# A change to a kernel

A Trainium2 kernel in Tile. Each change is traced through the code before it is run; then its result is given, and at the end why.

## The inputs

From the reference program:

~~~python
D_MODEL = 1024
BATCH = 1
SEQ = 1024
DEPTH = 1
GRID_W = 64
CTX_LEN = 256
D_MIX = D_MODEL
SSD_WIDTH = D_MIX // 2
SSD_HEADDIM = 64
SSD_HEADS = SSD_WIDTH // SSD_HEADDIM
SSD_GROUPS = 2
HEADS_PER_GROUP = SSD_HEADS // SSD_GROUPS
SSD_STATE = 128
SSD_CONV = 3
SSD_CHUNK = 128
XBC_WIDTH = SSD_WIDTH + 2 * SSD_GROUPS * SSD_STATE
FNET_WIDTH = D_MIX // 4
FNET_GROUPS = 4
FNET_GDIM = FNET_WIDTH // FNET_GROUPS
POOL_WINDOWS = (2, 4, 8, 16)
POOL_WIDTH = D_MIX // 4
POOL_GDIM = POOL_WIDTH // len(POOL_WINDOWS)
D_FF = 256 * ((8 * D_MODEL // 3 + 255) // 256)
FFN_CONV = 3
OFF_Z = 0
OFF_XBC = OFF_Z + SSD_WIDTH
OFF_DT = OFF_XBC + XBC_WIDTH
OFF_FNET = OFF_DT + 2 * SSD_HEADS
OFF_POOL = OFF_FNET + FNET_WIDTH
N_IN = OFF_POOL + POOL_WIDTH
ALPHA = (2.0 * DEPTH) ** 0.25
BETA = (8.0 * DEPTH) ** -0.25
EPS = 1e-6
kernel_name = "hybrid_ssd_fourier_pool_convffn_prefix"
~~~

The reference program's inputs, by name, type and shape:

~~~text
x: float32 [1, 1024, 1024]
c: float32 [1, 1024]
ctx: float32 [1, 256, 1024]
c_ctx: float32 [1024]
w_ada: float32 [1, 1024, 6144]
b_ada: float32 [1, 6144]
w_in: float32 [1, 1024, 2064]
ssd_conv_w: float32 [1, 3, 1024]
ssd_conv_b: float32 [1, 1024]
ssd_dt_bias: float32 [1, 2, 8]
ssd_a_log: float32 [1, 2, 8]
ssd_d: float32 [1, 8]
ssd_norm_w: float32 [1, 512]
fnet_w: float32 [1, 4, 64, 64]
pool_w: float32 [1, 4, 64, 64]
pool_scale: float32 [1, 256]
w_out: float32 [1, 1024, 1024]
ln1_g: float32 [1, 1024]
ln1_b: float32 [1, 1024]
ffn_w_up: float32 [1, 1024, 5632]
ffn_conv_w: float32 [1, 3, 3, 5632]
ffn_conv_b: float32 [1, 5632]
ffn_w_down: float32 [1, 2816, 1024]
ln2_g: float32 [1, 1024]
ln2_b: float32 [1, 1024]
~~~

## The kernel

This version passes the check below. Parts that the changes do not touch are left out, as marked.

~~~python
import math
from contextlib import ExitStack
import concourse.bass as bass
import concourse.tile as tile
from concourse import mybir
from concourse._compat import with_exitstack
F32 = mybir.dt.float32
F32R = mybir.dt.float32r
AF = mybir.ActivationFunctionType
ALU = mybir.AluOpType
PSUM = bass.MemoryType.PSUM
P = 128
D = 1024
T = 1024
NT = T // P
KD = D // P
NCTX = 256
DFF = 2816
NPAIR = DFF // P
ALPHA = 2.0 ** 0.25
EPS = 1e-6
def rev_ap(t, hi, n):
    a = t[:, hi : hi + 1]
    return bass.AP(a.tensor, a.offset, [list(a.ap[0]), [-1, n]])
# ... lines 25 to 30 left out
):
    nc = tc.nc
    V, S, G, TE = nc.vector, nc.scalar, nc.gpsimd, nc.tensor
# ... lines 34 to 36 left out
    cp = ctx.enter_context(tc.tile_pool(name="cp", bufs=1))
    hp = ctx.enter_context(tc.tile_pool(name="hp", bufs=1))
    psx = [None, None, None]
    def open_psum(na, nb):
        if psx[0] is not None:
            psx[0].close()
        psx[:] = ExitStack(), na, nb
        psx.append(psx[0].enter_context(tc.tile_pool(name=f"ps{na}", bufs=1, space=PSUM, reuse_waits="tile")))
    open_psum(3, 2)
    sm = ctx.enter_context(tc.tile_pool(name="sm", bufs=2))
    qp = ctx.enter_context(tc.tile_pool(name="qp", bufs=1))
    slx = ExitStack()
    sl = slx.enter_context(tc.tile_pool(name="sl", bufs=1))
    def psa(name):
        return psx[-1].tile([P, 1024], F32, tag="A", name=name, bufs=psx[1])
    def psb(name):
        return psx[-1].tile([P, 512], F32, tag="B", name=name, bufs=psx[2])
    def qt(tag, name, shape=(P, 1024), dt=F32):
        return qp.tile(list(shape), dt, tag=tag, name=name)
    rings = {"raw": ("wr0", "wr1"), "W": ("W0", "W1"), "EM": ("EM0", "EM1"), "wp": ("w0", "w1")}
    rings["EU"] = ("EM0", "q12", "EM1", "q13")
    turn = {}
    def ring(key, name, shape=(P, 1024), dt=F32):
        i = turn[key] = turn.get(key, -1) + 1
        return qt(rings[key][i % len(rings[key])], name, shape, dt)
    def half(tag, name, shape=(P, 512), dt=F32):
        return sl.tile(list(shape), dt, tag=tag, name=name, bufs=2)
    xr = {}
    def load_x(t):
        xr[t] = qt(f"q{t}", f"xr{t}")
        nc.sync.dma_start(xr[t], x[t * P : (t + 1) * P, :])
    load_x(0)
    mat = cp.tile([P, 4, P], F32, name="mat")
    nc.sync.dma_start(mat, k_mat)
    ident, tri_f, tri_b, ones = mat[:, 0, :], mat[:, 1, :], mat[:, 2, :], mat[:, 3, :]
# ... lines 72 to 84 left out
    tp = psb("prow_t")
    TE.transpose(tp[:, :P], prow, ident)
    col = cp.tile([P, 70], F32, name="col")
    V.tensor_copy(col, tp[:, :70])
    V.tensor_scalar(col[:, 62:70], col[:, 62:70], 1.0, None, op0=ALU.add)
    epsc = cp.tile([P, 1], F32, name="epsc")
    V.memset(epsc, EPS)
    sil = cp.tile([P, KD, 32], F32, tag="sil", name="sil")
# ... lines 93 to 95 left out
    def cw(tap, tl):
        return col[:, 16 + tap * 8 + tl : 17 + tap * 8 + tl]
    def cb(tl):
        return col[:, 40 + tl : 41 + tl]
    def htile(tag, name):
        return hp.tile([P, KD, 512], F32R, tag=tag, name=name)
    def newton(r, v, n, name):
        t = sm.tile([P, n], F32, tag=f"rt{n}", name=f"{name}_t")
        if n == 1:
            V.tensor_scalar(t, r, r, v, op0=ALU.mult, op1=ALU.mult)
            V.tensor_scalar(t, t, -0.5, 1.5, op0=ALU.mult, op1=ALU.add)
            q = sm.tile([P, n], F32, tag=f"rq{n}", name=f"{name}_q")
            V.tensor_scalar(q, t, r, None, op0=ALU.mult)
            return q
        V.tensor_tensor(t, r, r, op=ALU.mult)
        V.tensor_tensor(t, t, v, op=ALU.mult)
        V.tensor_scalar(t, t, -0.5, 1.5, op0=ALU.mult, op1=ALU.add)
        q = sm.tile([P, n], F32, tag=f"rq{n}", name=f"{name}_q")
        V.tensor_tensor(q, r, t, op=ALU.mult)
        return q
    def rstd(var, n, name, scale=1.0):
        v = sm.tile([P, n], F32, tag=f"rv{n}", name=f"{name}_v")
        V.tensor_scalar(v, var, scale, EPS, op0=ALU.mult, op1=ALU.add)
        s = sm.tile([P, n], F32, tag=f"rs{n}", name=f"{name}_s")
        S.activation(s, v, AF.Sqrt)
        r = sm.tile([P, n], F32, tag=f"rr{n}", name=f"{name}_r")
        V.reciprocal(r, s)
        return newton(r, v, n, name)
    def ln_stats(srcs, name):
        n = len(srcs)
        mv = sm.tile([P, n, 2], F32, tag=f"bmv{n}", name=f"{name}_mv")
        for i, src in enumerate(srcs):
            st = sm.tile([P, 2, 6], F32, tag="bst", name=f"{name}_st{i}")
# ... lines 129 to 132 left out
        nmr = sm.tile([P, n], F32, tag=f"nmr{n}", name=f"{name}_nmr")
# ... lines 134 to 138 left out
    def modulate(xns, c0, c1, sc, sh, hi, lo, tmps, lo_eng, name, via_act=False):
        n = len(xns)
        w, kk = n * P, 4 // n
        for k0 in range(c0, c1, kk):
            pt = psb(f"{name}_{k0}")
            for k in range(kk):
                for i, xn in enumerate(xns):
                    TE.transpose(pt[:, k * w + i * P : k * w + i * P + P], xn[:, (k0 + k) * P : (k0 + k + 1) * P], ident)
            tmp = tmps()
            a = hi(k0, k0 + kk)
            for k in range(kk):
# ... lines 150 to 152 left out
                elif not via_act:
                    S.activation(a[:, k, :], src, AF.Identity, bias=sh(k0 + k), scale=sc(k0 + k))
                    V.tensor_scalar(tmp[:, k * w : k * w + w], src, sc(k0 + k), sh(k0 + k), op0=ALU.mult, op1=ALU.add)
                else:
                    S.activation(tmp[:, k * w : k * w + w], src, AF.Identity, bias=sh(k0 + k), scale=sc(k0 + k))
            tv = tmp[:, 0:512].rearrange("p (k n) -> p k n", n=w)
            if via_act == 2 and (k0 // kk) % 2:
                S.copy(a, tv)
            elif via_act:
                V.tensor_copy(a, tv)
            lo_eng().tensor_tensor(lo(k0, k0 + kk), tv, a.bitcast(F32), op=ALU.subtract)
    def cycle(*items):
        st = [-1]
        def nxt():
            st[0] += 1
            return items[st[0] % len(items)]
        return nxt
    def split(raw, hi, lo, eng=None):
        S.activation(hi, raw, AF.Identity)
        (eng or G).tensor_tensor(lo, raw, hi.bitcast(F32), op=ALU.subtract)
    ZW = 264
    def wraw(name):
        return ring("raw", name, [P, 4, ZW])
    wtags = cycle(("wh0", "wl0"), ("wh1", "wl1"))
    def wblock(c0, name, tags=None):
        raw = wraw(f"{name}_r")
        rv = raw[:].rearrange("p a b -> p (a b)")[:, 0:1024].rearrange("p (k n) -> p k n", n=P)
        nc.sync.dma_start(rv, w_in[:, c0 : c0 + P].rearrange("(k p) n -> p k n", p=P))
        th, tl = tags or wtags()
        wh, wl = qt(th, f"{name}_h", [P, KD, P], F32R), qt(tl, f"{name}_l", [P, KD, P], F32R)
        split(rv, wh[:], wl[:], V)
        return wh, wl
    def zload(j, q):
        raw = wraw(f"zb{j}{q}_r")
        rows = w_in[q * 512 : (q + 1) * 512, :].rearrange("(k p) n -> p k n", p=P)
        if j == 0:
            nc.sync.dma_start(raw[:, :, 0:16], rows[:, :, 1536:1552])
            nc.sync.dma_start(raw[:, :, 16:ZW], rows[:, :, 0:248])
        else:
            nc.sync.dma_start(raw, rows[:, :, 248:512])
        return raw
    def zsplit(j, q, raw, tags):
        wh, wl = qt(tags[0], f"zb{j}{q}_h", [P, 4, ZW], F32R), qt(tags[1], f"zb{j}{q}_l", [P, 4, ZW], F32R)
        split(raw[:], wh[:], wl[:], G if (j, q) == (1, 1) else V)
        return wh, wl
    wa = {}
    watag = cycle(*(f"q{i}" for i in range(8, 14)))
    def load_wa(qd):
        for kk in range(KD):
            if kk % 2 == 0:
                t = qt(watag(), f"wa{qd}{kk}", [P, 2, 2, 256])
            wa[qd, kk] = t[:, kk % 2]
            src = w_ada[kk * P : (kk + 1) * P, 0:2048].rearrange("p (s n) -> p s n", s=2)
            nc.sync.dma_start(wa[qd, kk], src[:, :, qd * 256 : qd * 256 + 256])
    zb = {}
    ztags = {(0, 0): ("wh0", "wl0"), (0, 1): ("wh1", "wl1"), (1, 0): ("X0", "X1"), (1, 1): ("X2", "X3")}
    def load_z(q):
        zr = [zload(j, q) for j in range(2)]
        for j in range(2):
            zb[j, q] = zsplit(j, q, zr[j], ztags[j, q])
# ... lines 213 to 225 left out
    ada1 = sl.tile([P, 2, 8, 2], F32, name="ada1")
    def ada_quarter(qd):
# ... lines 228 to 235 left out
        for q in range(2):
            TE.transpose(pcol[:, q * 64 : q * 64 + 64], arow[0:64, q * P : q * P + P], ident[0:64, 0:64])
        f = slice(qd * 2, qd * 2 + 2)
        pcv = pcol[:, 0:128].rearrange("p (q s j) -> p s q j", s=2, j=32)
        bias = col[:, 54:70].rearrange("p (s f) -> p s f", s=2)[:, :, f]
        V.tensor_tensor(ada1[:, :, f, :], pcv[:, :, :, 0:2], bias.unsqueeze(3).broadcast_to([P, 2, 2, 2]), op=ALU.add)
    tmps = cycle(lambda: half("xw", "ht"), lambda: half("bc", "ht"))
    def latents(gi, c0, c1):
        modulate([xr[4 * gi + i] for i in range(4)], c0, c1, lambda k: ada1[:, 1, k, 0:1], lambda k: ada1[:, 0, k, 0:1],
                 lambda a, b: hh[gi][:, a:b, :], lambda a, b: hl[gi][:, a:b, :], lambda: tmps()(), cycle(V), f"h{gi}")
    def norm(dst, src, mu, r, nmr, i, eng):
        if eng is S:
            S.activation(dst, src, AF.Identity, bias=nmr[:, i : i + 1], scale=r[:, i : i + 1])
        else:
            eng.tensor_scalar(dst, src, mu[:, i : i + 1], r[:, i : i + 1], op0=ALU.subtract, op1=ALU.mult)
    st = ln_stats([xr[t] for t in range(4)], "ln1_0")
    for i in range(4):
        norm(xr[i], xr[i], *st, i, V)
    def d3(name):
        return sl.tile([P, 10, 16], F32, name=name)
    dtr = sl.tile([P, 10, 16], F32, tag="dtr", name="dtr")
    zs = nc.dram_tensor("z_scratch", [T, 512], F32, kind="Internal").ap()
    def dt_perm(ap):
        return ap.rearrange("p (d g h) -> p d g h", d=2, g=2)
    def dt_out(tl):
        return dtr[:, tl, :].rearrange("p (g d h) -> p d g h", d=2, g=2)
    def zmm(pt, j, t, k, first, last):
        wh, wl = zb[j, k // 4]
        ah = hh[t // 4][:, k, (t % 4) * P : (t % 4 + 1) * P]
        al = hl[t // 4][:, k, (t % 4) * P : (t % 4 + 1) * P]
        for i, (a, b) in enumerate(((ah, wh), (ah, wl), (al, wh))):
            TE.matmul(pt[:, j * 512 : j * 512 + ZW], a, b[:, k % 4, :], start=first and i == 0, stop=last and i == 2)
    def z_out(t, pt):
        V.tensor_copy(dt_out(t), dt_perm(pt[:, 0:16]))
        zst = ring("EM", f"zst{t}", [P, 512])
        S.activation(zst[:, 0:248], pt[:, 16:ZW], AF.Silu)
        S.activation(zst[:, 248:512], pt[:, 512 : 512 + ZW], AF.Silu)
        nc.sync.dma_start(zs[t * P : (t + 1) * P, :], zst)
    ahead = [psa(f"pz{t}") for t in range(3)]
    def z_part(qd, ts):
        for t in ts:
            for j in range(2):
                for k in range(2 * qd, 2 * qd + 2):
                    zmm(ahead[t], j, t, k, k == 0, k == KD - 1)
# ... lines 280 to 293 left out
    def z_tile(t):
        pt = psa(f"pz{t}")
        for j in range(2):
            for k in range(KD):
                zmm(pt, j, t, k, k == 0, k == KD - 1)
        z_out(t, pt)
    z_tile(3)
    latents(1, 0, 8)
    adar = nc.dram_tensor("ada_scratch", [32, P], F32, kind="Internal").ap()
# ... lines 303 to 305 left out
    def ada_piece(i):
        j, kk, q = i // 16, (i % 16) // 2, i % 2
        o = 2048 + j * 2048 + q * 1024
        if i % 16 < 2:
            aacc[j, q] = qt(f"q{6 + q}", f"aacc{j}{q}")
            G.memset(aacc[j, q], 0.0)
            nc.sync.dma_start(aacc[j, q][0:1, :], b_ada[0:1, o : o + 1024])
        t = qt(ptags[i], f"wad{i}")
        nc.sync.dma_start(t, w_ada[kk * P : (kk + 1) * P, o : o + 1024])
        av = aacc[j, q][:]
        V.scalar_tensor_tensor(av, t, sil[:, kk, 0:1], av, op0=ALU.mult, op1=ALU.add)
    def ada_rows(j):
        assert npiece[0] >= 16 * (j + 1)
        pt = psb(f"pada{j}")
        arw = half("xw", f"arw{j}")
        for b in range(4):
            TE.matmul(pt[32 * b : 32 * b + 32, :], ones[:, 0:32], aacc[j, b // 2][:, (b % 2) * 512 : (b % 2) * 512 + 512],
                      start=True, stop=True)
        S.copy(arw, pt)
        for b in range(4):
            nc.sync.dma_start(adar[j * 16 + b * 4 : j * 16 + b * 4 + 4, :].rearrange("(o a) b -> o (a b)", o=1),
                              arw[32 * b : 32 * b + 1, :])
    npiece = [0]
    def pieces(n):
        for _ in range(n):
            if npiece[0] < 32:
                ada_piece(npiece[0])
                npiece[0] += 1
# ... lines 334 to 346 left out
    def proj_feat(w, pt, mids=()):
        mids = list(mids)
        wh, wl = w
        for k in range(KD):
            for i, (a, b) in enumerate(((wh, hh), (wh, hl), (wl, hh))):
                for q in range(2):
                    TE.matmul(pt[:, q * 512 : q * 512 + 512], a[:, k, :], b[q][:, k, :],
                              start=k == 0 and i == 0, stop=k == KD - 1 and i == 2)
            if k % 2 == 1 and mids:
                for f in mids.pop(0):
                    f()
    def proj_ctx(whk, wlk, pt):
        i = 0
        for k in range(KD):
            ch_, cl_ = hch[k // 4][:, k % 4, :], hcl[k // 4][:, k % 4, :]
            for a, b in ((whk(k), ch_), (whk(k), cl_), (wlk(k), ch_)):
                TE.matmul(pt[:, 0:NCTX], a, b, start=i == 0, stop=i == 23)
                i += 1
    def dt_ctx():
        pt = psb("pdtc")
        proj_ctx(lambda k: zb[0, k // 4][0][:, k % 4, 0:P], lambda k: zb[0, k // 4][1][:, k % 4, 0:P], pt)
        dct = half("xw", "dct", [P, NCTX])
        V.tensor_copy(dct[0:16, :], pt[0:16, 0:NCTX])
        return dct
    par = sl.tile([P, 40], F32, name="par")
    nc.sync.dma_start(par[:, 0:16], ssd_dt_bias[0].rearrange("d h -> (d h)").partition_broadcast(P))
    nc.sync.dma_start(par[:, 16:32], ssd_a_log[0].rearrange("d h -> (d h)").partition_broadcast(P))
    nc.sync.dma_start(par[:, 32:40], ssd_d[0].partition_broadcast(P))
    dcol = par[:, 32:40]
    pe = sl.tile([P, 2, 17], F32, name="pe")
    nc.sync.dma_start(pe, k_pool)
    parp = sl.tile([P, 32], F32, name="parp")
    for j in range(2):
        V.tensor_copy(parp[:, 16 * j : 16 * j + 16].rearrange("p (g d h) -> p d g h", d=2, g=2),
                      dt_perm(par[:, 16 * j : 16 * j + 16]))
    def b10(ap):
        return ap.unsqueeze(1).broadcast_to([P, 10, 16])
    dtv, etot, ecs, ncs = (d3(n) for n in ("dtv", "etot", "ecs", "ncs"))
    nea = sl.tile([P, 16], F32, name="nea")
    wdec = sl.tile([P, 10, 16], F32, name="wdec")
    scr = nc.dram_tensor("cs_scratch", [P, P], F32, kind="Internal").ap()
    dts = {}
    def dsel(ap, d):
        return ap.rearrange("p (t d h) -> p t d h", d=2, h=4)[:, :, d, :]
    def dv(t, tl, d):
        return t[:, tl, :].rearrange("p (g d h) -> p g d h", g=2, d=2)[:, :, d, :]
    def decay_a(dct):
        for j in range(2):
            pt = psb(f"pdct{j}")
            TE.transpose(pt[:, 0:16], dct[0:16, j * P : (j + 1) * P], ident[0:16, 0:16])
            V.tensor_copy(dt_out(8 + j), dt_perm(pt[:, 0:16]))
        dtmp = qt("q15", "dtmp", [P, 6, 10, 16])
        dt1, dt2, dt3, dA, cs, tot = (dtmp[:, i] for i in range(6))
        V.tensor_tensor(dtr, dtr, b10(parp[:, 0:16]), op=ALU.add)
        V.tensor_scalar(dt1, dtr, -1.0, None, op0=ALU.mult)
        V.tensor_tensor(dt1, dt1, dtr, op=ALU.min)
        S.activation(dt1, dt1, AF.Exp)
        S.activation(nea, parp[:, 16:32], AF.Exp)
        V.tensor_scalar(dt2, dt1, 2.0, None, op0=ALU.add)
        V.reciprocal(dt3, dt2)
        V.tensor_tensor(dt1, dt1, dt3, op=ALU.mult)
        V.tensor_tensor(dt2, dt1, dt1, op=ALU.mult)
        V.tensor_scalar(dt3, dt2, 1.0 / 15.0, None, op0=ALU.mult)
        for m in (13, 11, 9, 7, 5, 3):
            V.scalar_tensor_tensor(dt3, dt3, 1.0 / m, dt2, op0=ALU.add, op1=ALU.mult)
        V.scalar_tensor_tensor(dt3, dt3, 1.0, dt1, op0=ALU.add, op1=ALU.mult)
        V.tensor_scalar(dtr, dtr, 0.0, None, op0=ALU.max)
        V.scalar_tensor_tensor(dtv, dt3, 2.0, dtr, op0=ALU.mult, op1=ALU.add)
        V.tensor_scalar(nea, nea, -1.0, None, op0=ALU.mult)
        V.tensor_tensor(dA, dtv, b10(nea[:]), op=ALU.mult)
        dts.update(dA=dA, cs=cs, tot=tot)
    def decay_b():
        dAf = dts["dA"].rearrange("p t n -> p (t n)")
        cs, tot = dts["cs"], dts["tot"]
        pt = psb("pcs")
        TE.matmul(pt[:, 0:160], tri_f, dAf, start=True, stop=True)
        TE.matmul(pt[:, 160:320], tri_b, dAf, start=True, stop=True)
        TE.matmul(pt[:, 320:480], ones, dAf, start=True, stop=True)
        csf = cs.rearrange("p t n -> p (t n)")
        V.tensor_copy(dsel(csf, 0), dsel(pt[:, 0:160], 0))
        V.tensor_copy(dsel(csf, 1), dsel(pt[:, 160:320], 1))
        V.tensor_copy(tot.rearrange("p t n -> p (t n)"), pt[:, 320:480])
        S.activation(etot, tot, AF.Exp)
        S.activation(ecs, cs, AF.Exp)
        V.tensor_scalar(ncs, cs, -1.0, None, op0=ALU.mult)
        V.tensor_tensor(wdec, tot, cs, op=ALU.subtract)
        S.activation(wdec, wdec, AF.Exp)
        V.tensor_tensor(wdec, wdec, dtv, op=ALU.mult)
        V.tensor_tensor(dv(wdec, 8, 0), dv(wdec, 8, 0), dv(etot, 9, 0), op=ALU.mult)
        V.tensor_tensor(dv(wdec, 9, 1), dv(wdec, 9, 1), dv(etot, 8, 1), op=ALU.mult)
    def decay_c():
        csf = dts["cs"].rearrange("p t n -> p (t n)")
        pt = psb("pcsT")
        TE.transpose(pt[:, 0:P], csf[:, 0:128], ident)
        csT = half("xw", "csT", [P, P])
        V.tensor_copy(csT, pt[:, 0:P])
        nc.sync.dma_start(scr, csT)
    blocks = [("B", 4), ("C", 6), ("B", 5), ("C", 7), ("x", 0), ("x", 1), ("x", 2), ("x", 3)]
    bT, cT, btok, xtok = [None] * 2, [None] * 2, [None] * 2, [None] * 4
    btc = sl.tile([P, 2, 256], F32, name="btc")
    xtc = [None]
    def xch(ch):
        return xtok[ch // 2][:, ch % 2, :]
    def conv1d(pt, n, tl, acc):
        S.activation(acc[:, 0:n], pt[:, 0:n], AF.Identity, bias=cb(tl), scale=cw(1, tl))
        V.scalar_tensor_tensor(acc[:, 1:n], pt[:, 0 : n - 1], cw(0, tl), acc[:, 1:n], op0=ALU.mult, op1=ALU.add)
        V.scalar_tensor_tensor(acc[:, 0 : n - 1], pt[:, 1:n], cw(2, tl), acc[:, 0 : n - 1], op0=ALU.mult, op1=ALU.add)
        S.activation(acc[:, 0:n], acc[:, 0:n], AF.Silu)
# ... lines 455 to 473 left out
    def block_b(kind, tl, dst, acc):
        if kind == "C":
            return
        tts = [psb(f"tt{tl}{h}") for h in range(2)]
        for q in range(NT):
            TE.transpose(tts[q // 4][:, (q % 4) * P : (q % 4 + 1) * P], dst[:, q * P : (q + 1) * P], ident)
        if kind == "x":
            if tl == 0:
                xtok[:] = [qt(f"X{i}", f"xt{i}", [P, 2, 512]) for i in range(4)]
                xtc[0] = qt("q14", "xtc", [P, 2, 512])
            for q in range(4):
                (V.tensor_copy if q % 2 else S.copy)(xtok[q][:, :, tl * P : (tl + 1) * P],
                                                     tts[q // 2][:, (q % 2) * 256 : (q % 2) * 256 + 256].rearrange("p (a n) -> p a n", n=P))
        else:
            btok[tl - 4] = qt(f"q{tl}", f"btok{tl}", [P, NT, P])
            for h in range(2):
                (S.copy if h else V.tensor_copy)(btok[tl - 4][:, h * 4 : h * 4 + 4, :], tts[h][:].rearrange("p (a n) -> p a n", n=P))
        tt = psb(f"ttc{tl}")
        for q in range(2):
            TE.transpose(tt[:, q * P : (q + 1) * P], acc[:, q * P : (q + 1) * P], ident)
        o = xtc[0][:, :, tl * P : (tl + 1) * P] if tl < 4 else btc[:, :, (tl - 4) * P : (tl - 3) * P]
        V.tensor_copy(o, tt[:, 0:256].rearrange("p (a n) -> p a n", n=P))
    t12 = mat[:, 1:3, :]
    ms = nc.dram_tensor("m_scratch", [NT, P, 1024], F32, kind="Internal").ap()
    def chunk_pre(ch, g):
        l = slice(ch * P, ch * P + P)
        pg = psb(f"pg{ch}{g}")
        TE.matmul(pg[:, 0:P], bT[g][:, l], cT[g][:, l], start=True, stop=True)
        eu = ring("EU", f"EU{ch}{g}", [P, 2, 4, P])
        E, U = eu[:, 0], eu[:, 1]
        gt = sl.tile([P, 2, P], F32, tag="gt", name=f"gt{ch}{g}")
        V.tensor_tensor(gt, pg[:, 0:P].unsqueeze(1).broadcast_to([P, 2, P]), t12, op=ALU.mult)
        f = g * 8
        V.tensor_tensor(U, gt[:, 0, :].unsqueeze(1).broadcast_to([P, 4, P]),
                        dtv[:, ch, f : f + 4].unsqueeze(2).broadcast_to([P, 4, P]), op=ALU.mult)
        for h in range(4):
            f, b = g * 8 + h, g * 8 + 4 + h
            if h % 2 == 0:
                bc = half("bc", f"bc{ch}{g}{h}", [P, 2, 2, P])
                r = scr[ch * 16 + f : ch * 16 + f + 1, :]
                nc.sync.dma_start(bc, bass.AP(r.tensor, r.offset, [[0, P], [4 * P, 2], [P, 2], [1, P]]))
                if g == 0:
                    G.tensor_tensor(E[:, h : h + 2, :], bc[:, 0],
                                    ncs[:, ch, f : f + 2].unsqueeze(2).broadcast_to([P, 2, P]), op=ALU.add)
                else:
                    for i in range(2):
                        S.activation(E[:, h + i, :], bc[:, 0, i, :], AF.Identity, bias=ncs[:, ch, f + i : f + i + 1])
            if g == 1:
                V.scalar_tensor_tensor(E[:, h, :], bc[:, 1, h % 2, :], ncs[:, ch, b : b + 1], E[:, h, :], op0=ALU.add,
                                       op1=ALU.min)
            else:
                S.activation(bc[:, 1, h % 2, :], bc[:, 1, h % 2, :], AF.Identity, bias=ncs[:, ch, b : b + 1])
                if h % 2:
                    V.tensor_tensor(E[:, h - 1 : h + 1, :], E[:, h - 1 : h + 1, :], bc[:, 1], op=ALU.min)
            V.scalar_tensor_tensor(U[:, h, :], gt[:, 1, :], dtv[:, ch, b : b + 1], U[:, h, :], op0=ALU.mult, op1=ALU.add)
        S.activation(E, E, AF.Exp)
        G.tensor_tensor(U, U, E, op=ALU.mult)
        nc.sync.dma_start(ms[ch][:, g * 512 : g * 512 + 512], U.rearrange("p a b -> p (a b)"))
    order = (4, 5, 6, 7, 3, 2, 1, 0)
    pres = [(ch, 0) for ch in order] + [(ch, 1) for ch in order]
    def pre(n):
        return [lambda a=pres.pop(0): chunk_pre(*a) for _ in range(min(n, len(pres)))]
    dct = [None]
    def dtc():
        dct[0] = dt_ctx()
    todo = {0: [[dtc], [], [], [lambda: decay_a(dct[0])]], 1: [[], [lambda: block_b(*prev)], [], [decay_b]],
            2: [[], [decay_c], [], []]}
    prev = None
    for bi in range(8):
        w = wnext
        if bi < 7:
            wnext = wblock(512 + blocks[bi + 1][1] * P, f"wx{blocks[bi + 1][1]}")
# ... lines 546 to 554 left out
    ss = nc.dram_tensor("s_scratch", [NT, P, 2, 512], F32, kind="Internal").ap()
    def xweight(eng, src, tl, d, name):
        xw = half("xw", name, [P, 2, 256])
        eng.tensor_tensor(xw[:].rearrange("p g (h q) -> p g h q", q=64),
                          src.rearrange("p (g h q) -> p g h q", g=2, q=64),
                          dv(wdec, tl, d).unsqueeze(3).broadcast_to([P, 2, 4, 64]), op=ALU.mult)
        return xw
    stag = [cycle("q6", "q7"), cycle("q12", "q13")]
    state = [None, None]
    def init_state(d):
        pt = psb(f"pinit{d}")
        xw = [xweight(V if j else G, xtc[0][:, j, :], 8 + j, d, f"xwc{d}{j}") for j in range(2)]
        for g in range(2):
            for j in range(2):
                TE.matmul(pt[:, g * 256 : g * 256 + 256], btc[:, j, g * P : g * P + P], xw[j][:, g, :],
                          start=j == 0, stop=j == 1)
        state[d] = qt(stag[d](), f"st{d}_0", [P, 2, 256])
        S.copy(state[d], pt[:].rearrange("p (g n) -> p g n", g=2))
        nc.sync.dma_start(ss[7 * d][:, d, :], state[d][:].rearrange("p g n -> p (g n)"))
    def state_step(n, d):
        ch = 7 - n if d else n
# ... lines 576 to 580 left out
        V.tensor_tensor(dst[:].rearrange("p g (h q) -> p g h q", q=64),
                                      src[:].rearrange("p g (h q) -> p g h q", q=64),
                                      dv(etot, ch, d).unsqueeze(3).broadcast_to([P, 2, 4, 64]), op=ALU.mult)
        V.tensor_tensor(dst, dst, pt[:].rearrange("p (g n) -> p g n", g=2), op=ALU.add)
        state[d] = dst
        nc.sync.dma_start(ss[ch + 1 - 2 * d][:, d, :], dst[:].rearrange("p g n -> p (g n)"))
    def steps(n):
        return [lambda: state_step(n, 0), lambda: state_step(n, 1)]
    PQW = [None]
    def four_weights():
        pq = qt("q15", "PQW", [P, 768])
        G.memset(pq, 0.0)
        PQ = pq[:, 0:512].rearrange("p (j q n) -> p j q n", j=2, q=2)
        pw = pq[:, 512:768].rearrange("p (j n) -> p j n", j=2)
        cf = half("bc", "cf", [P, 3, P])
        c64, fw = cf[:, 0:2, :], cf[:, 2, :].rearrange("p (j d) -> p j d", j=2)
        nc.sync.dma_start(c64, k_c64)
# ... lines 598 to 611 left out
    def four_fold(j, f, tag):
# ... lines 613 to 618 left out
        V.tensor_tensor(fe[:, 1:512], f[:, 1:512], r, op=ALU.add)
        V.tensor_tensor(fo[:, 1:512], f[:, 1:512], r, op=ALU.subtract)
        f4t = qt(tag, f"f4{j}")
        f4 = f4t[:].rearrange("p (a n) -> p a n", n=256)
        for a, src, op in ((0, fe, ALU.add), (1, fe, ALU.subtract), (2, fo, ALU.subtract), (3, fo, ALU.add)):
            V.tensor_tensor(f4[:, a, 1:256], src[:, 1:256], rev_ap(src, 511, 255), op=op)
        V.tensor_tensor(f4[:, 0, 0:1], fe[:, 0:1], fu[:, 0:1], op=ALU.add)
        V.tensor_tensor(f4[:, 1, 0:1], fe[:, 0:1], fu[:, 0:1], op=ALU.subtract)
        V.memset(f4[:, 2, 0:1], 0.0)
        V.tensor_copy(f4[:, 3, 0:1], fo[:, 256:257])
        ex = sm.tile([P, 4], F32, tag="fex", name=f"fex{j}")
        V.tensor_copy(ex[:, 0:1], fe[:, 256:257])
        V.tensor_reduce(ex[:, 2:4], f4[:, 0, :].rearrange("p (n e) -> p e n", e=2), axis=mybir.AxisListType.X, op=ALU.add)
        V.tensor_tensor(ex[:, 1:2], ex[:, 2:3], ex[:, 3:4], op=ALU.subtract)
        V.tensor_tensor(ex[:, 1:2], ex[:, 1:2], ex[:, 0:1], op=ALU.add)
        return f4t, ex
    fts = {}
    def four_chan(j, f4t, ex):
        PQ = PQW[0][0]
# ... lines 638 to 646 left out
        yx = sm.tile([P, 3], F32, tag="fyx", name=f"fyx{j}")
# ... lines 648 to 650 left out
    def four_dft(j, y):
        ft, yx = fts[j]
        py = psa(f"py{j}")
# ... lines 654 to 662 left out
        def strided(ap, first, step, n):
            a = ap[:, first : first + 1]
            return bass.AP(a.tensor, a.offset, [list(a.ap[0]), [step, n]])
        V.tensor_tensor(strided(y, 1, 2, 256), py[:, 256:512], yo[:, 256:512], op=ALU.add)
        V.tensor_tensor(strided(y, 1023, -2, 256), py[:, 256:512], yo[:, 256:512], op=ALU.subtract)
        for i in range(2):
            sc = yx[:, 0:1] if i == 0 else yx[:, 2:3]
# ... lines 670 to 673 left out
            V.scalar_tensor_tensor(strided(y, 1024 - 2 * m0, -4, n), strided(py, m0, 2, n), sc, strided(yo, m0, 2, n),
                                   op0=ALU.add, op1=ALU.subtract)
        V.tensor_copy(y[:, 512:513], yx[:, 1:2])
    W = T + 32
    def proj_p(j, w, mids):
        pt = psa(f"pp{j}")
        proj_feat(w, pt, mids)
        t = qt(f"q{8 + j}", f"pT{j}", [P, W])
        G.memset(t[:, 0:16], 0.0)
        G.memset(t[:, T + 16 : W], 0.0)
        S.copy(t[:, 16 : T + 16], pt)
        return t
    def pool_sums(j, p):
        def wt(name):
            return ring("W", f"{name}_{j}", [P, W])
# ... lines 689 to 703 left out
    def pool_res(j, p):
        for hf in range(2):
            r = slice(hf * 64, hf * 64 + 64)
            s = psums[j][hf]
            V.scalar_tensor_tensor(p[r, 24 : T + 8], s[r, 24 : T + 8], pe[r, j, 16:17], p[r, 24 : T + 8],
                                   op0=ALU.mult, op1=ALU.subtract)
            for a, b in ((16, 0), (T + 8, 8)):
                V.tensor_tensor(s[r, a : a + 8], s[r, a : a + 8], pe[r, j, b : b + 8], op=ALU.mult)
                V.tensor_tensor(p[r, a : a + 8], s[r, a : a + 8], p[r, a : a + 8], op=ALU.subtract)
    def pool_mix(j, p):
        pool_res(j, p)
        pw = PQW[0][1]
        pts = [psb(f"ppool{j}{q}") for q in range(2)]
        for q in range(2):
            TE.matmul(pts[q], pw[:, j, :], p[:, 16 + q * 512 : 528 + q * 512], start=True, stop=True)
        for q in range(2):
            S.activation(p[:, q * 512 : q * 512 + 512], pts[q], AF.Identity, scale=col[:, 52 + j : 53 + j])
    zzt = cycle(*(["bc"]))
    yT = [None] * 4
    ytag = {2: "q0", 3: "q12", 1: "q13", 0: "q7"}
    lastc = [None]
    loads = {}
    def chunk_load(ch):
        M = ring("EM", f"M{ch}", [P, 8, P])
        nc.sync.dma_start(M[:].rearrange("p a b -> p (a b)"), ms[ch])
        st = ring("S", f"S{ch}", [P, 2, 512])
        nc.sync.dma_start(st, ss[ch])
        zz = half("bc", f"z{ch}")
        nc.sync.dma_start(zz, zs[ch * P : (ch + 1) * P, :])
        loads[ch] = M, st, zz
    rings["S"] = ("q10", "q11")
    rings["t1"] = ("q4",)
    def chunk_y(ch):
        l = slice(ch * P, ch * P + P)
        xt = xch(ch)
        M, st, zz = loads[ch]
        y = half("xw", f"y{ch}")
        G.tensor_tensor(y[:].rearrange("p (h q) -> p h q", q=64), xt.rearrange("p (h q) -> p h q", q=64),
                        dcol.unsqueeze(2).broadcast_to([P, 8, 64]), op=ALU.mult)
        t1 = ring("t1", f"t1_{ch}", [P, 2, 2, 256])
        pos = []
        for g in range(2):
            po = psb(f"po{ch}{g}")
            pos.append(po)
            for d in range(2):
                TE.matmul(po[:, d * 256 : d * 256 + 256], cT[g][:, l], st[:, d, g * 256 : g * 256 + 256], start=True,
                          stop=True)
        pd = psb(f"pd{ch}")
        for i in range(8):
            TE.matmul(pd[:, i * 64 : i * 64 + 64], M[:, i, :], xt[:, i * 64 : i * 64 + 64], start=True, stop=True)
        for g in range(2):
            V.tensor_tensor(t1[:, g].rearrange("p d (h q) -> p (d h) q", q=64),
                            pos[g][:].rearrange("p (a q) -> p a q", q=64),
                            ecs[:, ch, g * 8 : g * 8 + 8].unsqueeze(2).broadcast_to([P, 8, 64]), op=ALU.mult)
        yv = y[:].rearrange("p (g n) -> p g n", g=2)
        V.tensor_tensor(y, y, pd, op=ALU.add)
        for d in range(2):
            V.tensor_tensor(yv, yv, t1[:, :, d, :], op=ALU.add)
        V.tensor_tensor(y, y, zz, op=ALU.mult)
        ssq = sm.tile([P, 2], F32, tag="ss", name=f"ss{ch}")
        for g in range(2):
            S.activation(zz[:, g * 256 : g * 256 + 256], y[:, g * 256 : g * 256 + 256], AF.Square,
                         accum_out=ssq[:, g : g + 1])
        r = sm.tile([P, 2], F32, tag="sr", name=f"sr{ch}")
        S.activation(r, ssq, AF.Ln, bias=epsc, scale=1.0 / 256.0)
        S.activation(r, r, AF.Exp, scale=-0.5)
        return ch, y, yv, ssq, r
    def chunk_norm(ch, y, yv, ssq, r):
        v = sm.tile([P, 2], F32, tag="sv", name=f"sv{ch}")
        V.tensor_scalar(v, ssq, 1.0 / 256.0, EPS, op0=ALU.mult, op1=ALU.add)
        r = newton(r, v, 2, f"ssn{ch}")
        V.tensor_tensor(yv, yv, r.unsqueeze(2).broadcast_to([P, 2, 256]), op=ALU.mult)
    def chunk_out(ch, y, *_):
        py = psb(f"pyt{ch}")
        for k in range(4):
            TE.transpose(py[:, k * P : k * P + P], y[:, k * P : k * P + P], ident)
        if yT[ch // 2] is None:
            yT[ch // 2] = qt(ytag[ch // 2], f"yT{ch // 2}", [P, 4, 256])
        for k in range(4):
            S.activation(yT[ch // 2][:, k, (ch % 2) * P : (ch % 2) * P + P], py[:, k * P : k * P + P], AF.Identity,
                         scale=col[:, 48 + k : 49 + k])
    def Y(i):
        def f():
            if i > 0:
                chunk_norm(*lastc[0])
            if i < NT:
                cur = chunk_y(order[i])
            if i > 0:
                chunk_out(*lastc[0])
            if i < NT:
                lastc[0] = cur
            if i + 2 < NT:
                chunk_load(order[i + 2])
        return f
    KO = (0, 1, 2, 3, 4, 6, 5, 7)
# ... lines 799 to 801 left out
    def wo_prep(i):
        if i == 0:
            g1b[0] = qt("q5", "g1b")
            nc.sync.dma_start(g1b[0], adar[0:8, :].rearrange("a b -> (a b)").partition_broadcast(P))
        k = KO[i]
        raw = ring("raw", f"wor{k}")
        nc.sync.dma_start(raw, w_out[k * P : (k + 1) * P, :])
        (G if i % 2 else V).tensor_tensor(raw, raw, g1b[0], op=ALU.mult)
        wo[k] = qt(wotag[i][0], f"woh{k}", dt=F32R), qt(wotag[i][1], f"wol{k}", dt=F32R)
        split(raw[:], wo[k][0][:], wo[k][1][:], V if i % 2 else G)
    yh, yl = [None, None], [None, None]
    leng = cycle(G, V)
    def yhl():
        if yh[0] is None:
            for q in range(2):
                yh[q], yl[q] = htile(f"H{q}", f"yh{q}"), htile(f"H{2 + q}", f"yl{q}")
    def y_split(*prs):
        yhl()
        for pr in prs:
            q, s = pr // 2, slice((pr % 2) * 256, (pr % 2) * 256 + 256)
            split(yT[pr][:], yh[q][:, 0:4, s], yl[q][:, 0:4, s], leng())
    def fp_split(*js):
        yhl()
        for j in js:
            yy = (f0[0], f1[0], p0, p1)[j]
            for q in (1, 0):
                split(yy[:, q * 512 : q * 512 + 512], yh[q][:, 4 + j, :], yl[q][:, 4 + j, :], leng())
    xatag = ("X0", "EM0", "q7", "q13", "q3", "q2", "q4", "q5")
    xa = [None] * NT
    def out_mm(pt, t, k, first, last):
        q = t // 4
        a = yh[q][:, k, (t % 4) * P : (t % 4 + 1) * P]
        b = yl[q][:, k, (t % 4) * P : (t % 4 + 1) * P]
        for i, (u, v) in enumerate(((a, wo[k][0]), (a, wo[k][1]), (b, wo[k][0]))):
            for nb in range(2):
                TE.matmul(pt[:, nb * 512 : nb * 512 + 512], u, v[:, nb * 512 : nb * 512 + 512],
                          start=first and i == 0, stop=last and i == 2)
    def out_tiles(ts, mids={}):
        pts = [psa(f"pout{t}") for t in ts]
        for i, k in enumerate(KO):
            for f in mids.get(i, ()):
                f()
            for t, pt in zip(ts, pts):
                out_mm(pt, t, k, i == 0, i == KD - 1)
        for t, pt in zip(ts, pts):
            xa[t] = qt(xatag[t], f"xa{t}")
            nc.sync.dma_start(xa[t], x[t * P : (t + 1) * P, :])
            V.scalar_tensor_tensor(xa[t], xa[t], ALPHA, pt, op0=ALU.mult, op1=ALU.add)
# ... lines 850 to 889 left out
    post = ctx.enter_context(tc.tile_pool(name="post", bufs=1, reuse_waits="tile"))
    lng = qt("EM1", "ln1g")
    nc.sync.dma_start(lng, ln1_g[0].partition_broadcast(P))
    lnb = post.tile([P, D], F32, tag="p1", name="ln1b")
    nc.sync.dma_start(lnb, ln1_b[0].partition_broadcast(P))
    a2r = post.tile([16, P], F32, tag="p2", name="a2r")
    nc.sync.dma_start(a2r, adar[8:24, :])
    xnc = cycle(lambda n: qt("q10", n), lambda n: qt("q11", n), lambda n: post.tile([P, D], F32, tag="p0", name=n))
    def post1(t):
        st = ln_stats([xa[t]], f"pn1_{t}")
        V.scalar_tensor_tensor(xa[t], xa[t], st[0], lng, op0=ALU.subtract, op1=ALU.mult)
        V.scalar_tensor_tensor(xa[t], xa[t], st[1], lnb, op0=ALU.mult, op1=ALU.add)
        st = ln_stats([xa[t]], f"ln2_{t}")
        xn = xnc()(f"xn{t}")
        norm(xn, xa[t], *st, 0, V if t < 2 else S)
        return xn
    h2h, h2l = [None, None], [None, None]
    rings["ht2"] = ("wr0", "wr1")
    httmp = cycle(lambda: qt("X1", "h2t", [P, 512]), lambda: post.tile([P, 512], F32, tag="p3", name="h2t"))
    ht4 = cycle(*[lambda g=g: qt(g, "h2t", [P, 512]) for g in ("wr0", "wr1", "X1")], lambda: post.tile([P, 512], F32, tag="p3", name="h2t"))
    def post2(ts, xns):
        q = ts[0] // 4
        if h2h[q] is None:
            h2h[q], h2l[q] = htile(f"H{q}", f"h2h{q}"), htile(f"H{2 + q}", f"h2l{q}")
        o = (min(ts) % 4) * P
        xs = [xn for _, xn in sorted(zip(ts, xns), key=lambda a: a[0])]
        modulate(xs, 0, 8, lambda k: ada2[:, 8 + k : 9 + k], lambda k: ada2[:, k : k + 1],
                 lambda a, b: h2h[q][:, a:b, o : o + 2 * P], lambda a, b: h2l[q][:, a:b, o : o + 2 * P],
                 lambda: (ht4 if ts[0] > 4 else httmp)()(),
                 cycle(G) if ts[0] > 1 else cycle(G, V), f"h2_{ts[0]}", 2 if ts[0] == 1 else 1)
    n76 = post1(7), post1(6)
    pt = psb("pa2")
    TE.transpose(pt[:, 0:16], a2r, ident[0:16, 0:16])
    ada2 = cp.tile([P, 16], F32, name="ada2")
    V.tensor_copy(ada2[:, 0:8], pt[:, 0:8])
# ... lines 925 to 935 left out
    NCT = 2 * NPAIR
    chan = [(n // 2) + (n % 2) * NPAIR for n in range(NCT)]
    utags = cycle(("wh0", "wl0"), ("wh1", "wl1"))
    def up_weights(n):
        ct = chan[n]
        raw = ring("ht2", f"wur{ct}", [P, KD, P])
        nc.sync.dma_start(raw, w_up[:, ct * P : (ct + 1) * P].rearrange("(k p) n -> p k n", p=P))
        th, tl = utags()
        wh, wl = qt(th, f"wuh{ct}", [P, KD, P], F32R), qt(tl, f"wul{ct}", [P, KD, P], F32R)
        split(raw[:], wh[:], wl[:])
        return wh, wl
    cvtag = cycle("p0", "p1", "p2")
    def cvt(name, shape=(P, T)):
        return post.tile(list(shape), F32, tag=cvtag(), name=name)
    ffc = cp.tile([P, 440], F32, tag="sil", name="ffc")
    ffr = post.tile([110, 4, P], F32, tag="p2", name="ffr")
# ... lines 952 to 976 left out
    def conv2d(pt, ct, rows, acc=None):
        before = lastv[0] if acc is None else None
# ... lines 979 to 982 left out
        for a, b in rows:
            S.activation(acc[:, a * 64 : b * 64], pt[:, a * 64 : b * 64], AF.Identity, bias=ffc[:, 396 + ct : 397 + ct],
                         scale=ffc[:, 176 + ct : 177 + ct])
            for i, (dy, dx) in enumerate(taps):
                w = (dy + 1) * 3 + dx + 1
                r0, r1 = max(a, -dy), min(b, 16 - max(0, dy))
                c0, c1 = max(0, -dx), 64 - max(0, dx)
                dst = av[:, r0:r1, c0:c1]
                with tc.issue_after(before.ins) if before and i == 0 else ExitStack():
# ... lines 992 to 996 left out
    def up_half(pt, w, q):
        for k in range(KD):
            for j, (a, b) in enumerate(((w[0], h2h), (w[0], h2l), (w[1], h2h))):
                TE.matmul(pt[:, q * 512 : q * 512 + 512], a[:, k, :], b[q][:, k, :],
                          start=k == 0 and j == 0, stop=k == KD - 1 and j == 2)
# ... lines 1002 to 1011 left out
    for j in range(4):
        TE.transpose(pt[:, j * 110 : j * 110 + 110], ffr[:, j, :], ident[0:110, 0:110])
    V.tensor_copy(ffc, pt[:, 0:440])
    for n in range(3):
# ... lines 1016 to 1020 left out
    g2b = post.tile([P, D], F32, tag="p3", name="g2b")
# ... lines 1022 to 1024 left out
    for n in range(NCT):
# ... lines 1026 to 1051 left out
        tg = gtags[i % 4]
        gh, gl = qt(tg[0], f"gh{i}", dt=F32R), qt(tg[1], f"gl{i}", dt=F32R)
        for h in range(parts):
            s = slice(h * T // parts, (h + 1) * T // parts)
# ... lines 1056 to 1060 left out
        G.tensor_tensor(raw, raw, g2b, op=ALU.mult)
# ... lines 1062 to 1072 left out
    NG = len(group)
    accs = {}
    def last_mm(t, a, b):
        for nb in range(2):
            s = slice(nb * 512, nb * 512 + 512)
            for m in range(a, b):
                _, gh, gl, wh, wl = group[m]
                u, v = gh[:, t * P : (t + 1) * P], gl[:, t * P : (t + 1) * P]
                for i, (u_, v_) in enumerate(((u, wh), (u, wl), (v, wh))):
                    TE.matmul(accs[t][nb], u_, v_[:, s], start=m == 0 and i == 0, stop=m == NG - 1 and i == 2)
    def last_acc(t, one):
        if one:
            pt = psa(f"pl{t}")
            accs[t] = pt[:, 0:512], pt[:, 512:1024], pt
        else:
            accs[t] = psb(f"pl{t}0"), psb(f"pl{t}1"), None
    NPOOL = 5
    def post_last(t):
# ... lines 1091 to 1099 left out
        if late or t == NPOOL - 1:
            mv = sm.tile([P, 2], F32, tag="bmv1", name=f"pn2_{t}_mv")
            st = sm.tile([P, 2, 6], F32, tag="bst", name=f"pn2_{t}_st")
# ... lines 1103 to 1107 left out
        else:
            sc = cvt(f"lnsc{t}")
            acc2 = sm.tile([P, 2], F32, tag="lnacc", name=f"lnacc{t}")
            S.activation(sc, z, AF.Identity, accum_out=acc2[:, 0:1])
            nmu = sm.tile([P, 1], F32, tag="nmu", name=f"nmu{t}")
# ... lines 1113 to 1115 left out
        if not late:
            nmr = sm.tile([P, 1], F32, tag="nmr1", name=f"nmr{t}")
# ... lines 1118 to 1150 left out
    mat = np.zeros((P, 4, P), np.float32)
# ... lines 1152 to 1178 left out
_INS = ["x", "c", "ctx", "c_ctx", "w_ada", "b_ada", "w_in", "ssd_conv_w", "ssd_conv_b", "ssd_dt_bias", "ssd_a_log",
        "ssd_d", "ssd_norm_w", "fnet_w", "pool_w", "pool_scale", "w_out", "ln1_g", "ln1_b", "ffn_w_up", "ffn_conv_w",
        "ffn_conv_b", "ffn_w_down", "ln2_g", "ln2_b"]
_CONSTS = ["k_mat", "k_dft", "k_c64", "k_pool"]
_OUTS = [((1, T, D), "float32")]
def kernel(**inputs):
# ... lines 1185 to 1192 left out
    for name in _INS + _CONSTS:
        a = _np.ascontiguousarray(cst[name] if name in cst else inputs[name])
        arrays[f"in_{name}_dram"] = a
        args.append(nc.dram_tensor(f"in_{name}_dram", a.shape, _mybir.dt.from_np(a.dtype), kind="ExternalInput").ap())
    for i, (shape, dtype) in enumerate(_OUTS):
        dt = _mybir.dt.from_np(_np.dtype(dtype))
        args.append(nc.dram_tensor(f"out_{i}_dram", shape, dt, kind="ExternalOutput").ap())
# ... lines 1200 to 1205 left out
~~~

## The check

Each version is built for the chip and then run in the instruction-level simulator with its race detector on. The run must end, and the outputs must be finite and agree with the reference within bounds. A version can fail by a data race, a semaphore race, a deadlock, NaN or inf, wrong values, a read of memory that it has not written, or a refusal by the build. The simulator fills memory that was never written with NaN and refuses most reads of bytes that still belong to an earlier tile. Tile gives a tile its slot at its first write; tiles of one tag take their slots in the order in which the code first writes them, while other ready work may be reordered; a deadlock over slots is found when the kernel is built.

## Change 1, to the kernel above

~~~diff
--- before.py
+++ after.py
@@ -381,7 +381,7 @@
                       dt_perm(par[:, 16 * j : 16 * j + 16]))
     def b10(ap):
         return ap.unsqueeze(1).broadcast_to([P, 10, 16])
-    dtv, etot, ecs, ncs = (d3(n) for n in ("dtv", "etot", "ecs", "ncs"))
+    dtv, etot, ecs, ncs, ldt = (d3(n) for n in ("dtv", "etot", "ecs", "ncs", "ldt"))
     nea = sl.tile([P, 16], F32, name="nea")
     wdec = sl.tile([P, 10, 16], F32, name="wdec")
     scr = nc.dram_tensor("cs_scratch", [P, P], F32, kind="Internal").ap()
@@ -414,6 +414,11 @@
         V.scalar_tensor_tensor(dtv, dt3, 2.0, dtr, op0=ALU.mult, op1=ALU.add)
         V.tensor_scalar(nea, nea, -1.0, None, op0=ALU.mult)
         V.tensor_tensor(dA, dtv, b10(nea[:]), op=ALU.mult)
+        V.tensor_scalar(dt2, dtv, 1e-36, None, op0=ALU.max)
+        S.activation(dt1, dt2, AF.Ln)
+        S.activation(dt3, dt1, AF.Exp, scale=-1.0)
+        V.tensor_tensor(dt3, dt3, dt2, op=ALU.mult)
+        V.scalar_tensor_tensor(ldt, dt3, -1.0, dt1, op0=ALU.add, op1=ALU.add)
         dts.update(dA=dA, cs=cs, tot=tot)
     def decay_b():
         dAf = dts["dA"].rearrange("p t n -> p (t n)")
@@ -428,7 +433,7 @@
         V.tensor_copy(tot.rearrange("p t n -> p (t n)"), pt[:, 320:480])
         S.activation(etot, tot, AF.Exp)
         S.activation(ecs, cs, AF.Exp)
-        V.tensor_scalar(ncs, cs, -1.0, None, op0=ALU.mult)
+        V.tensor_tensor(ncs, ldt, cs, op=ALU.subtract)
         V.tensor_tensor(wdec, tot, cs, op=ALU.subtract)
         S.activation(wdec, wdec, AF.Exp)
         V.tensor_tensor(wdec, wdec, dtv, op=ALU.mult)
@@ -493,41 +498,35 @@
             TE.transpose(tt[:, q * P : (q + 1) * P], acc[:, q * P : (q + 1) * P], ident)
         o = xtc[0][:, :, tl * P : (tl + 1) * P] if tl < 4 else btc[:, :, (tl - 4) * P : (tl - 3) * P]
         V.tensor_copy(o, tt[:, 0:256].rearrange("p (a n) -> p a n", n=P))
-    t12 = mat[:, 1:3, :]
     ms = nc.dram_tensor("m_scratch", [NT, P, 1024], F32, kind="Internal").ap()
+    later = mybir.dt.uint32
+    skip = sl.tile([P, NT, 8], F32, name="skip")
+    below = sl.tile([P, P], F32, name="below")
+    V.tensor_tensor(below, mat[:, 3, :], tri_f, op=ALU.subtract)
+    junk = sl.tile([P, P], F32, name="junk")
     def chunk_pre(ch, g):
         l = slice(ch * P, ch * P + P)
         pg = psb(f"pg{ch}{g}")
         TE.matmul(pg[:, 0:P], bT[g][:, l], cT[g][:, l], start=True, stop=True)
+        gt = sl.tile([P, P], F32, tag="gt", name=f"gt{ch}{g}", bufs=2)
+        V.tensor_copy(gt, pg[:, 0:P])
+        gd = sm.tile([P, 1], F32, tag="gd", name=f"gd{ch}{g}")
+        V.scalar_tensor_tensor(junk, pg[:, 0:P], 1.0, ident, op0=ALU.mult, op1=ALU.mult, accum_out=gd)
+        f = g * 8
+        V.scalar_tensor_tensor(skip[:, ch, g * 4 : g * 4 + 4], dtv[:, ch, f + 4 : f + 8], gd, dcol[:, g * 4 : g * 4 + 4],
+                               op0=ALU.mult, op1=ALU.add)
         eu = ring("EU", f"EU{ch}{g}", [P, 2, 4, P])
         E, U = eu[:, 0], eu[:, 1]
-        gt = sl.tile([P, 2, P], F32, tag="gt", name=f"gt{ch}{g}")
-        V.tensor_tensor(gt, pg[:, 0:P].unsqueeze(1).broadcast_to([P, 2, P]), t12, op=ALU.mult)
-        f = g * 8
-        V.tensor_tensor(U, gt[:, 0, :].unsqueeze(1).broadcast_to([P, 4, P]),
-                        dtv[:, ch, f : f + 4].unsqueeze(2).broadcast_to([P, 4, P]), op=ALU.mult)
         for h in range(4):
             f, b = g * 8 + h, g * 8 + 4 + h
             if h % 2 == 0:
                 bc = half("bc", f"bc{ch}{g}{h}", [P, 2, 2, P])
                 r = scr[ch * 16 + f : ch * 16 + f + 1, :]
                 nc.sync.dma_start(bc, bass.AP(r.tensor, r.offset, [[0, P], [4 * P, 2], [P, 2], [1, P]]))
-                if g == 0:
-                    G.tensor_tensor(E[:, h : h + 2, :], bc[:, 0],
-                                    ncs[:, ch, f : f + 2].unsqueeze(2).broadcast_to([P, 2, P]), op=ALU.add)
-                else:
-                    for i in range(2):
-                        S.activation(E[:, h + i, :], bc[:, 0, i, :], AF.Identity, bias=ncs[:, ch, f + i : f + i + 1])
-            if g == 1:
-                V.scalar_tensor_tensor(E[:, h, :], bc[:, 1, h % 2, :], ncs[:, ch, b : b + 1], E[:, h, :], op0=ALU.add,
-                                       op1=ALU.min)
-            else:
-                S.activation(bc[:, 1, h % 2, :], bc[:, 1, h % 2, :], AF.Identity, bias=ncs[:, ch, b : b + 1])
-                if h % 2:
-                    V.tensor_tensor(E[:, h - 1 : h + 1, :], E[:, h - 1 : h + 1, :], bc[:, 1], op=ALU.min)
-            V.scalar_tensor_tensor(U[:, h, :], gt[:, 1, :], dtv[:, ch, b : b + 1], U[:, h, :], op0=ALU.mult, op1=ALU.add)
-        S.activation(E, E, AF.Exp)
-        G.tensor_tensor(U, U, E, op=ALU.mult)
+            S.activation(E[:, h, :], bc[:, 0, h % 2, :], AF.Exp, bias=ncs[:, ch, f : f + 1])
+            S.activation(U[:, h, :], bc[:, 1, h % 2, :], AF.Exp, bias=ncs[:, ch, b : b + 1])
+        V.copy_predicated(E, below.bitcast(later).unsqueeze(1).broadcast_to([P, 4, P]), U)
+        V.tensor_tensor(U, E, gt.unsqueeze(1).broadcast_to([P, 4, P]), op=ALU.mult)
         nc.sync.dma_start(ms[ch][:, g * 512 : g * 512 + 512], U.rearrange("p a b -> p (a b)"))
     order = (4, 5, 6, 7, 3, 2, 1, 0)
     pres = [(ch, 0) for ch in order] + [(ch, 1) for ch in order]
@@ -739,7 +738,7 @@
         M, st, zz = loads[ch]
         y = half("xw", f"y{ch}")
         G.tensor_tensor(y[:].rearrange("p (h q) -> p h q", q=64), xt.rearrange("p (h q) -> p h q", q=64),
-                        dcol.unsqueeze(2).broadcast_to([P, 8, 64]), op=ALU.mult)
+                        skip[:, ch, :].unsqueeze(2).broadcast_to([P, 8, 64]), op=ALU.mult)
         t1 = ring("t1", f"t1_{ch}", [P, 2, 2, 256])
         pos = []
         for g in range(2):
~~~

### Trace

1. The hunks, in order.
- Hunk 1: adds `ldt` to the `d3` tiles, [P, 10, 16] fp32 in pool `sl`, 640 bytes per partition.
- Hunk 2: five instructions at the end of `decay_a`: `max`, `Ln`, `Exp`, `mult`, and a `scalar_tensor_tensor` that writes `ldt`. They use `dt1`, `dt2`, `dt3` of `dtmp` (tag `q15`).
- Hunk 3: `ncs` becomes `ldt - cs` in place of `-cs`.
- Hunk 4: removes `t12`; adds `skip` [P, 8, 8], `below` [P, P], `junk` [P, P] in `sl`; `gt` becomes [P, P] with `bufs=2`; adds `gd` [P, 1] in `sm`; two VectorE reads of the PSUM tile `pg` (tag B); `E` and `U` are written by `Exp` directly, then `copy_predicated` and a multiply; the `min` is removed.
- Hunk 5: `chunk_y` reads `skip[:, ch, :]` in place of `dcol`.

2. Hunk 2. Is `dt2` still needed when it is overwritten? Its last earlier read is the loop over `m`, and `dt1`, `dt3` are last read by the lines that form `dtv`; Tile orders these by tile access. `dt2 = max(dtv, 1e-36)` is positive, so `dt1 = Ln(dt2)` is at least about -82.9. `Exp(-dt1)` is at most 1e36, below the fp32 limit of 3.4e38. `ldt = (dt3 - 1) + dt1` is one Newton step on the logarithm. All ten rows of `dtv` are written, so `ldt` is finite and whole.

3. Hunk 3. Is `ldt` written before it is read? `todo` runs `decay_a` in block 0 and `decay_b` in block 1, so the write comes first in code. `ncs` is read only in `chunk_pre` among the printed lines.

4. New tiles. `below` is written at its definition from `mat[:, 3, :]` and `tri_f`, loaded by `nc.sync.dma_start(mat, k_mat)`. Growth in `sl`: 640 + 256 + 512 + 512 = 1920 bytes. `gt` was 1024 bytes in one slot and is 2 × 512 now. The total cannot be formed, because lines 34 to 36 and others are left out.

5. Indices of `skip`. For g = 0, `f = 0`: columns 0:4 get `dtv[:, ch, 4:8] * gd + dcol[:, 0:4]`. For g = 1, `f = 8`: columns 4:8 get `dtv[:, ch, 12:16] * gd + dcol[:, 4:8]`. In the (g d h) layout these are the d = 1 columns. `pres` holds all 16 pairs, so all 8 × 8 columns are written. Each `chunk_y(ch)` already needs `ms[ch]`, which the same `chunk_pre` calls store after writing `skip`. The calling lines are left out.

6. PSUM reads. `V.tensor_copy(gt, pg[:, 0:P])` and the `accum_out=gd` instruction both read columns 0:128, written by the matmul with `start=True, stop=True`. Both readers are on VectorE and Tile makes them wait for the matmul. The second has one PSUM tensor input and one SBUF input, `ident`; the Trainium skill, "PSUM — Partial Sum Buffer", allows a VectorE instruction one tensor input from PSUM. `junk` has a single slot and is rewritten 16 times on one engine, with Tile tracking the write-after-write. The `skip` line uses `gd` as a pointer scalar right after it is written, a read-after-write that Tile guards with a semaphore. All operands start at partition 0.

7. What the exponent is. The DMA fills `bc[p, d, i, t]` from row `ch*16 + f + 4d + i` of `scr`, with partition step 0. For ch = 4, g = 0, h = 0 these are rows 64, 65, 68, 69. For ch = 0, g = 1, h = 2, `f = 10` and the rows are 10, 11, 14, 15. So `bc` holds `cs` at position t, and the bias holds `ldt - cs` at position s, the partition. The forward exponent is `cs_f[t] - cs_f[s] + ldt[s]`, evaluated on all 128 × 128 pairs.

8. Its sign. `dA = dtv * nea` with `nea = -exp(a_log)` and `dtv` a softplus, so `dA` is never positive and `cs_f` falls along the chunk. On the triangle that `tri_f` keeps, the difference is at most 0. On the other triangle it is positive, the sum of |dA| over up to 127 positions. The backward exponent is the mirror. The old code took `min` of the two exponents before its single `S.activation(E, E, AF.Exp)`, so `Exp` never saw a positive argument. The new code applies `Exp` to both exponents over the full square.

9. Does it overflow? fp32 `exp` overflows above 88.7. The corner pair needs a mean |dA| above (88.7 - ldt)/127. With dt = 0.1, `ldt` is -2.3 and the bound is 91/127 = 0.72, met by exp(a_log) above 7.2. With dt near 0.7 it is met by exp(a_log) just above 1. The drawn values of `ssd_a_log` and `ssd_dt_bias` are not printed. One of 16 head-directions in one of 8 chunks suffices, so an overflow in a corner of `E[:, h, :]` or `U[:, h, :]` is likely but rests on the data. The Trainium skill, "ScalarE: Activation LUTs", says out-of-range inputs are clamped by the profile stage on the chip; what the simulator writes there it does not say.

10. Does an inf survive? `below = ones - tri_f` is 1.0 on the strict triangle that `tri_f` drops and 0.0 elsewhere; as uint32 that is 0x3F800000 or 0. `copy_predicated` overwrites `E` with `U` where the mask is nonzero, which is where `E` has the positive exponent. There `U` holds the backward value with difference at most 0. The positive part of `U` is not selected, and `V.tensor_tensor(U, E, gt..., op=ALU.mult)` overwrites all of `U` without reading it. The selection is a copy, so no inf × 0 arises. The store to `ms` is finite. The inf exists only between the `Exp` write and these two lines, and `copy_predicated` takes both `E` and `U` as operands while they hold it.

11. Values. On the forward triangle with the diagonal, M = exp(diff_f) × dt_f × G. On the strict other triangle, M = exp(diff_b) × dt_b × G. The old diagonal was G × (dt_f + dt_b); the missing dt_b × G[s, s] × x[s] enters through `skip`, with `gd` the diagonal of `pg`. The sum matches, given inclusive triangles; `_consts` is left out. `Exp` now takes `ldt` inside its argument, which adds an error of the order already present in `exp(diff)`.

12. Legality and removed waits. The mask is an integer view with a step-0 middle dim, inside one partition row. `E`, `U` and the mask are in SBUF at partition 0. The removed GpSimd instructions take no needed wait along: ScalarE reads `bc` and writes `eu`, and Tile derives those waits. `bc` has 2 slots and each is released after four activations; `gt` is released by the final multiply, which depends on no later allocation, so no slot cycle forms.

13. Weighing. No race, unwritten read or slot cycle appears, and the final values follow the old ones. The one fault found is the unmasked `Exp` of step 8, which by step 9 probably writes inf into `E` and `U` in an early `chunk_pre`. Step 10 shows the outputs stay finite, so the result turns on whether inf on the way stops the run; the listed failures include it. A refusal of `copy_predicated` or of the accumulator form would come earlier but has no printed support. The forecast is inf met at the `Exp` lines or at `copy_predicated`, with a pass as the next most likely result.

Verdict before the run: it produces NaN or inf (chance of passing: 40 in 100).

### Result

The version produced NaN or inf.

~~~text
NonfiniteError: dt.float32@bc400_1551_set+384:[[512, 128], [1, 128]]_acted has 24 nonfinite elements, 0.146484375%
~~~

## Trying a fix

Steps 8 and 9 found this fault. The message's `bc400` is the first half tile of chunk 4, group 0; offset 384 in rows of 512 is `bc[:, 1, 1, :]`, the backward `Exp` of head 1. Its result holds 24 nonfinite elements of 16384.

~~~diff
--- before.py
+++ after.py
@@ -524,6 +524,8 @@
                 r = scr[ch * 16 + f : ch * 16 + f + 1, :]
                 nc.sync.dma_start(bc, bass.AP(r.tensor, r.offset, [[0, P], [4 * P, 2], [P, 2], [1, P]]))
-            S.activation(E[:, h, :], bc[:, 0, h % 2, :], AF.Exp, bias=ncs[:, ch, f : f + 1])
-            S.activation(U[:, h, :], bc[:, 1, h % 2, :], AF.Exp, bias=ncs[:, ch, b : b + 1])
+            V.tensor_scalar(E[:, h, :], bc[:, 0, h % 2, :], ncs[:, ch, f : f + 1], 80.0, op0=ALU.add, op1=ALU.min)
+            V.tensor_scalar(U[:, h, :], bc[:, 1, h % 2, :], ncs[:, ch, b : b + 1], 80.0, op0=ALU.add, op1=ALU.min)
+        S.activation(E, E, AF.Exp)
+        S.activation(U, U, AF.Exp)
         V.copy_predicated(E, below.bitcast(later).unsqueeze(1).broadcast_to([P, 4, P]), U)
         V.tensor_tensor(U, E, gt.unsqueeze(1).broadcast_to([P, 4, P]), op=ALU.mult)
~~~

Every exponent, forward and backward, is now at most 80, and exp(80) is about 5.5e34, finite in fp32. Selected exponents are at most `ldt`, far below 80, so the cap alters only entries that are discarded. No tile or byte is added, and `bc` is still released after four reads. The risks left are a pointer scalar mixed with an immediate, and `copy_predicated` or the value bounds, which the stop came too early to test. A pass is likely. Chance of passing: 84 in 100.

The patched version passed the check.

The run confirms that capping the exponents at 80 removes the nonfinite results and that `copy_predicated` and the value bounds pass; the patched version was not run on a chip. It cures the fault, since no overflow is formed in `E` or `U`. It gives up the bias fused into `Exp`: eight `V.tensor_scalar` calls and two wide `Exp` calls replace eight `Exp` calls per `chunk_pre`. Selected values still follow the change.

## Why change 1 failed

The rule comes from the message: a nonfinite activation result stops the run, even if it is overwritten later. The original kernel was protected by the `min` before `S.activation(E, E, AF.Exp)`, which kept positive differences from `Exp`. The Trainium skill, "ScalarE: Activation LUTs", says the chip's profile stage clamps out-of-range inputs. Either way the failing version discards those entries before the store to `ms`.

The trace in hindsight. Step 8 decided it with "applies `Exp` to both exponents over the full square", and step 9 gave the overflow bound; both hold. Step 9 rested on unprinted values of `ssd_a_log` and `ssd_dt_bias`; steps 5 and 11 rested on left-out calling lines and `_consts`. The message settles that the drawn data overflows in a `chunk_pre` call for chunk 4, group 0, and that the run stops at the `Exp` itself, not at `copy_predicated`. The build accepted `copy_predicated` and the `accum_out=gd` form. The patched version keeps `below`, `skip` and `ldt` and passes, which supports step 11 in the simulator.

To carry over. When a change moves a mask or `min` from before `Exp` to after it, compare the largest argument on the entries that are discarded later with the fp32 limit of 88.7.
